# A change to a kernel

A Trainium2 kernel in Tile. Each change is traced through the code before it is run; then its result is given, and at the end why.

## The inputs

From the reference program:

~~~python
D_MODEL = 1024
BATCH = 1
SEQ = 1024
DEPTH = 2
GRID_W = 64
CTX_LEN = 256
N_EVEN = (DEPTH + 1) // 2
N_ODD = DEPTH // 2
DEEPNORM_ALPHA = (2 * DEPTH) ** 0.25
DEEPNORM_BETA = (8 * DEPTH) ** -0.25
LN_EPS = 1e-6
RMS_EPS = 1e-6
LRU_WIDTH = D_MODEL
LRU_HEADS = 16
LRU_HEAD_DIM = LRU_WIDTH // LRU_HEADS
CONV_W = 4
LRU_C = 8.0
FNET_GROUPS = 4
FNET_WIDTH = D_MODEL // 2
FNET_GROUP_DIM = FNET_WIDTH // FNET_GROUPS
MIX0_WIDTH = LRU_WIDTH + FNET_WIDTH
IN0_WIDTH = 2 * MIX0_WIDTH
MLA_HEADS = 16
Q_LORA = 256
KV_LORA = 128
QK_NOPE = 64
QK_ROPE = 32
V_DIM = 64
QK_DIM = QK_NOPE + QK_ROPE
MLA_WIDTH = MLA_HEADS * V_DIM
IN1_WIDTH = Q_LORA + KV_LORA + QK_ROPE + MLA_WIDTH
ROPE_PAIRS = QK_ROPE // 4
ROPE_THETA = 10000.0
ATTN_SCALE = QK_DIM ** -0.5
Q_BLOCK = 128
kernel_name = 'hybrid_rglru_fnet_mla_dit'
_drawn_inputs = setup_inputs
def setup_inputs(seed: int = 0) -> dict:
    key = jax.random.key(seed)
    keys = iter(jax.random.split(key, 40))
    def normal(shape, scale):
        return jax.random.normal(next(keys), shape, jnp.float32) * scale
    D = D_MODEL
    a0 = jax.random.uniform(next(keys), (N_EVEN, 2, LRU_WIDTH), jnp.float32, 0.9, 0.999)
    s = a0 ** (1.0 / LRU_C)
    lru_lambda = jnp.log(s) - jnp.log1p(-s)
    return {
        'x': normal((BATCH, SEQ, D), 1.0),
        'c': normal((BATCH, D), 1.0),
        'ctx': normal((BATCH, CTX_LEN, D), 1.0),
        'c_ctx': normal((D,), 1.0),
        'ada_w': normal((DEPTH, D, 3 * D), D ** -0.5),
        'ada_b': normal((DEPTH, 3 * D), 0.02),
        'ln_g': 1.0 + normal((DEPTH, D), 0.02),
        'ln_b': normal((DEPTH, D), 0.02),
        'w_in_rf': normal((N_EVEN, D, IN0_WIDTH), D ** -0.5),
        'conv_w': normal((N_EVEN, CONV_W, LRU_WIDTH), CONV_W ** -0.5),
        'conv_b': normal((N_EVEN, LRU_WIDTH), 0.02),
        'lru_gate_w': normal((N_EVEN, 2, 2, LRU_HEADS, LRU_HEAD_DIM, LRU_HEAD_DIM), LRU_HEAD_DIM ** -0.5),
        'lru_gate_b': normal((N_EVEN, 2, 2, LRU_WIDTH), 0.02),
        'lru_lambda': lru_lambda,
        'fnet_w': normal((N_EVEN, FNET_GROUPS, FNET_GROUP_DIM, FNET_GROUP_DIM), FNET_GROUP_DIM ** -0.5),
        'fnet_b': normal((N_EVEN, FNET_WIDTH), 0.02),
        'w_out_rf': normal((N_EVEN, MIX0_WIDTH, D), MIX0_WIDTH ** -0.5 * DEEPNORM_BETA),
        'w_in_mla': normal((N_ODD, D, IN1_WIDTH), D ** -0.5),
        'q_norm_g': 1.0 + normal((N_ODD, Q_LORA), 0.02),
        'kv_norm_g': 1.0 + normal((N_ODD, KV_LORA), 0.02),
        'w_uq': normal((N_ODD, Q_LORA, MLA_HEADS * QK_DIM), Q_LORA ** -0.5),
        'w_ukv': normal((N_ODD, KV_LORA, MLA_HEADS * (QK_NOPE + V_DIM)), KV_LORA ** -0.5),
        'w_out_mla': normal((N_ODD, MLA_WIDTH, D), MLA_WIDTH ** -0.5 * DEEPNORM_BETA),
    }
def setup_inputs(seed=0):
    import zlib
    import numpy as np
    out = dict(_drawn_inputs(seed))
    spreads = {}
    factors = {'lru_gate_b': 8.0, 'fnet_b': 8.0, 'q_norm_g': 8.0, 'kv_norm_g': 8.0}
    for name, (base, spread) in spreads.items():
        noise = np.random.default_rng([zlib.crc32(name.encode()), seed]).standard_normal(out[name].shape)
        drawn = base * np.exp(spread * noise) if base else spread * noise
        out[name] = jnp.asarray(drawn.astype(out[name].dtype))
    for name, factor in factors.items():
        out[name] = (out[name] * factor).astype(out[name].dtype)
    return out
~~~

## The kernel

This version passes the check below. Parts that the changes do not touch are left out, as marked.

~~~python
from contextlib import ExitStack
import numpy as np
import concourse.bass as bass
import concourse.tile as tile
from concourse import mybir
F32 = mybir.dt.float32
F32R = mybir.dt.float32r
AF = mybir.ActivationFunctionType
ALU = mybir.AluOpType
AX = mybir.AxisListType
PSUM = bass.MemoryType.PSUM
DRAM = bass.MemoryType.DRAM
P = 128
D = 1024
NC = 256
NL = 1024
T = NC + NL
KT = D // P
NT = T // P
H = 16
ALPHA = 4.0 ** 0.25
SCALE = 96.0 ** -0.5
LN_EPS = 1e-6
RMS_EPS = 1e-6
PB = 4
WA = 6
CH3 = ((0, 512), (512, 512), (1024, 256))
def _body(ctx, tc, ap, out, dbg=None):
    nc = tc.nc
    V, S, G, TE = nc.vector, nc.scalar, nc.gpsimd, nc.tensor
    dbg = dbg or {}
    def load(o, i):
        nc.sync.dma_start(out=o, in_=i)
    def f(x):
        return x.bitcast(F32)
    def pool(name, bufs=1, space=None, side=None):
        st = ExitStack()
        kw = {} if space is None else {"space": space}
        if side:
            kw["side"] = side
        p = st.enter_context(tc.tile_pool(name=name, bufs=bufs, reuse_waits="tile", **kw))
        return p, st.close
    def copy(eng, o, i):
        if eng is S:
            S.copy(out=o, in_=i)
        else:
            eng.tensor_copy(out=o, in_=i)
    def split(hi, lo, src, eh, el):
        copy(eh, hi, src)
        el.tensor_tensor(out=lo, in0=src, in1=f(hi), op=ALU.subtract)
    def mm3(o, lh, ll, rh, rl, start, stop):
        TE.matmul(o, lh, rh, start=start, stop=False)
        TE.matmul(o, lh, rl, start=False, stop=False)
        TE.matmul(o, ll, rh, start=False, stop=stop)
    const, const_c = pool("const")
    dram = ctx.enter_context(tc.tile_pool(name="dram", bufs=1, space=DRAM))
    ident = const.tile([P, P], F32, name="ident")
    load(ident, ap["ident"])
    vec = const.tile([P, ap["vec"].shape[1]], F32, name="vec")
# ... lines 60 to 65 left out
    def vv(n, i=0, w=1):
        return vec[:, off[n] + i : off[n] + i + w]
    lam = vv("lam", 0, 16)
    vpos = const.tile([P, 16], F32, name="vpos")
    vneg = const.tile([P, 16], F32, name="vneg")
    sp_p, sp_c = pool("sp")
    t0 = sp_p.tile([P, 16], F32, name="sp0")
    t1 = sp_p.tile([P, 16], F32, name="sp1")
    t2 = sp_p.tile([P, 16], F32, name="sp2")
    V.tensor_scalar(out=t0, in0=lam, scalar1=-1.0, scalar2=None, op0=ALU.mult)
    V.tensor_tensor(out=t1, in0=lam, in1=t0, op=ALU.min)
    S.activation(out=t1, in_=t1, func=AF.Exp)
    V.tensor_scalar(out=t2, in0=t1, scalar1=2.0, scalar2=None, op0=ALU.add)
    V.reciprocal(out=t2, in_=t2)
    V.tensor_tensor(out=t1, in0=t1, in1=t2, op=ALU.mult)
    V.tensor_tensor(out=t2, in0=t1, in1=t1, op=ALU.mult)
    NS = 8
    V.tensor_scalar(out=vneg, in0=t2, scalar1=2.0 / (2 * NS + 1), scalar2=2.0 / (2 * NS - 1), op0=ALU.mult, op1=ALU.add)
    for k in range(NS - 2, -1, -1):
        V.tensor_tensor(out=vneg, in0=vneg, in1=t2, op=ALU.mult)
        V.tensor_scalar(out=vneg, in0=vneg, scalar1=2.0 / (2 * k + 1), scalar2=None, op0=ALU.add)
    V.tensor_tensor(out=vneg, in0=vneg, in1=t1, op=ALU.mult)
    V.tensor_scalar(out=t0, in0=t0, scalar1=0.0, scalar2=None, op0=ALU.max)
    V.tensor_tensor(out=vpos, in0=vneg, in1=t0, op=ALU.add)
    V.tensor_scalar(out=vneg, in0=vpos, scalar1=-8.0, scalar2=None, op0=ALU.mult)
    V.tensor_scalar(out=vpos, in0=vpos, scalar1=8.0, scalar2=None, op0=ALU.mult)
    sp_c()
    cw = const.tile([P, 512], F32, name="cw")
    sw = const.tile([P, 512], F32, name="sw")
    z_ps, z_psc = pool("z_ps", 2, space=PSUM)
    g_ps, g_psc = pool("g_ps", 2, space=PSUM)
    def gtile(nm):
        return g_ps.tile([P, 512], F32, tag="g", name=nm)
    cond = const.tile([P, KT, 32], F32, name="cond")
    V.memset(cond, 0.0)
    cnd = const.tile([P, KT, 2], F32, name="cnd")
    load(cnd, ap["cond"])
    sgc = const.tile([P, KT, 2], F32, name="sgc")
    S.activation(out=sgc, in_=cnd, func=AF.Sigmoid)
    V.tensor_tensor(out=cond[:, :, 0:2], in0=cnd, in1=sgc, op=ALU.mult)
    mod = const.tile([P, 2, 2, 16], F32, name="mod")
    gate_dr = dram.tile([2, 2, D], F32, name="gate_dr")
    ut_p, ut_c = pool("ut", side="left")
    uh = [ut_p.tile([P, T], F32R, name=f"uh{k}") for k in range(KT)]
    ul = [ut_p.tile([P, T], F32R, name=f"ul{k}") for k in range(KT)]
    w_p, w_c = pool("w0", 2, side="left")
    ada_p, ada_c = pool("ada", side="right")
    def ada_mm(acc, w, kt, start, stop):
        for j in range(4):
            TE.matmul(acc[32 * j : 32 * j + 32, :], cond[:, kt, :], w[:, 512 * j : 512 * j + 512],
                      start=start, stop=stop, tile_position=(0, 32 * j))
    def ada_units(src, row, nm):
        us = []
        for kt in range(KT):
            def u(kt=kt):
                w = aw_p.tile([P, 2048], F32, tag="adaw", name=f"adaw{nm}{kt}")
                load(w, src[kt])
                acc = gtile(f"ada{nm}{kt}")
                ada_mm(acc, w, kt, True, True)
                if kt == 0:
                    V.tensor_copy(out=row, in_=acc)
                else:
                    V.tensor_tensor(out=row, in0=row, in1=acc, op=ALU.add)
            us.append(u)
        return us
    def ada_mod(l, row):
        tr = gtile(f"adatr{l}").rearrange("p (b c) -> p b c", b=4)
        for b in range(4):
            TE.transpose(tr[:, b, :], row[:, P * b : P * b + P], ident)
        bias = vv(f"adab{l}", 0, 16).rearrange("p (j b) -> p j b", b=4)
        for m in range(2):
            V.tensor_tensor(out=mod[:, l, m, :].rearrange("p (j b) -> p j b", b=4),
                            in0=tr.rearrange("p b (j r) -> p j b r", r=32)[:, :, :, m],
                            in1=bias, op=ALU.add)
        V.tensor_scalar(out=mod[:, l, :, 8:16], in0=mod[:, l, :, 8:16], scalar1=1.0, scalar2=None, op0=ALU.add)
    def ada_gate(row):
        gb = ada_p.tile([P, 512], F32, name="adagb")
        load(gb, ap["adab_g"])
        V.tensor_tensor(out=row, in0=row, in1=gb, op=ALU.add)
        for l in range(2):
            for hf in range(2):
                j = 2 * l + hf
                load(gate_dr[l][:, 512 * hf : 512 * hf + 512], row[32 * j : 32 * j + 2, :])
    a0_p, a0_c = pool("adaw0", 8, side="right")
    fw = a0_p.tile([P, 512], F32, bufs=1, name="fw")
    dft = [a0_p.tile([P, P], F32, bufs=1, name=n) for n in ("cosd", "sind")]
    def ada_part(h):
        acc = gtile(f"ada0{h}")
        for kt in range(KT):
            w = a0_p.tile([P, 512], F32, tag="adaw", name=f"adaw0{h}{kt}")
# ... lines 156 to 159 left out
        row = a0_p.tile([P, P], F32, tag="row", bufs=2, name=f"adarow0{h}")
        V.tensor_copy(out=row, in_=acc[:, 0:P])
        tr = gtile(f"adatr0{h}")
# ... lines 163 to 168 left out
        V.tensor_scalar(out=mod[:, 0, :, 8 + 2 * h : 10 + 2 * h], in0=mod[:, 0, :, 8 + 2 * h : 10 + 2 * h],
                        scalar1=1.0, scalar2=None, op0=ALU.add)
    xt_p, xt_c = pool("xt", 3, side="right")
    def u0(kt):
        x = xt_p.tile([P, T], F32, tag="xt", name=f"xt{kt}")
        load(x, ap["x_cm"][:, kt, :])
        for m, (a, b) in ((1, (0, NC)), (0, (NC, T))):
            V.tensor_scalar(out=x[:, a:b], in0=x[:, a:b], scalar1=mod[:, 0, m, 8 + kt : 9 + kt],
                            scalar2=mod[:, 0, m, kt : kt + 1], op0=ALU.mult, op1=ALU.add)
        split(uh[kt], ul[kt], x, S, V)
    def fold_dft():
        load(fw, ap["fw"])
        for d, n, o in zip(dft, ("cosd", "sind"), (cw, sw)):
            load(d, ap[n])
            ps = gtile(f"ps_{n}")
            TE.matmul(ps, d, fw, start=True, stop=True)
            S.copy(out=o, in_=ps)
    row1 = ada_p.tile([P, 512], F32, name="adarow1")
    rowg = ada_p.tile([P, 512], F32, name="adarowg")
    ada_work = ada_units(ap["ada_1"], row1, "m") + [lambda: ada_mod(1, row1)]
    ada_work += ada_units(ap["ada_g"], rowg, "g") + [lambda: ada_gate(rowg)]
    y_dr = dram.tile([12, P, T], F32, name="y_dr")
    def spread(work, n, i):
        return work[len(work) * i // n : len(work) * (i + 1) // n]
    def in0(m, work=()):
        wh, wl = ws.pop(m) if m in ws else w0_load(m)
        z = z_ps.tile([P, 1536], F32, tag="z", name=f"z{m}")
        for kt in range(KT):
            for wi, ui in ((wh, uh), (wh, ul), (wl, uh)):
                for a, n in CH3:
                    TE.matmul(z[:, a : a + n], wi[:, kt, :], ui[kt][:, a : a + n],
                              start=(kt == 0 and ui is uh and wi is wh),
                              stop=(kt == KT - 1 and wi is wl))
            for u in spread(work, KT, kt):
                u()
        return z
    def w0_load(m):
        w = w_p.tile([P, KT, P], F32, tag="w", name=f"w0_{m}")
        load(w, ap["w0"][m])
        wh = w_p.tile([P, KT, P], F32R, tag="wh", name=f"w0h_{m}")
        wl = w_p.tile([P, KT, P], F32R, tag="wl", name=f"w0l_{m}")
        split(wh, wl, w, V, G)
        return wh, wl
    ws = {}
    for h in range(4):
# ... lines 214 to 223 left out
    def silu_gate(m, p, work=()):
        z = in0(12 + m, work)
        sg = p.tile([P, T], F32, tag="sg", name=f"sg{m}")
        S.activation(out=sg, in_=z[:, :T], func=AF.Sigmoid)
        V.tensor_tensor(out=sg, in0=sg, in1=z[:, :T], op=ALU.mult)
        return sg
    def put(m, y):
        load(y_dr[m], y)
    lru, lru_c = pool("lru", side="right")
    def conv(j, work=()):
        z = in0(j, work)
        xc = lru.tile([P, T], F32, tag="xc", bufs=2, name=f"xc{j}")
        S.activation(out=xc, in_=z[:, :T], func=AF.Identity, scale=vv("convw", 4 * j + 1), bias=vv("convb", j))
        for k in (0, 2, 3):
            for s, e in ((0, NC), (NC, T)):
                lo, hi = max(s, s + 1 - k), min(e, e + 1 - k)
                V.scalar_tensor_tensor(out=xc[:, lo:hi], in0=z[:, lo + k - 1 : hi + k - 1],
                                       scalar=vv("convw", 4 * j + k), in1=xc[:, lo:hi], op0=ALU.mult, op1=ALU.add)
        gw = lru.tile([P, 4, P], F32, tag="gw", name=f"gw{j}")
        load(gw, ap["gw"][j])
        gh = lru.tile([P, 4, P], F32R, tag="gh", name=f"gh{j}")
        gl = lru.tile([P, 4, P], F32R, tag="gl", name=f"gl{j}")
        split(gh, gl, gw, V, G)
        xh = lru.tile([P, T], F32R, tag="xh", name=f"xh{j}")
        xl = lru.tile([P, T], F32R, tag="xl", name=f"xl{j}")
        split(xh, xl, xc, V, V)
        return xc, gh, gl, xh, xl
    def lt(nm):
        return lru.tile([P, T], F32, tag="lt", bufs=9, name=nm)
    def gate_units(j, c):
        xc, gh, gl, xh, xl = c
        gt = {}
        us = []
        for d in range(2):
            for g in range(2):
                for a, n in CH3:
                    def u(d=d, g=g, a=a, n=n):
                        if a == 0:
                            gt[d, g] = lt(f"gate{d}{g}_{j}")
                        ps = gtile(f"gps{j}{d}{g}{a}")
                        i = 2 * d + g
                        mm3(ps[:, :n], gh[:, i, :], gl[:, i, :], xh[:, a : a + n], xl[:, a : a + n], True, True)
                        S.activation(out=gt[d, g][:, a : a + n], in_=ps[:, :n], func=AF.Sigmoid, bias=vv("gateb", 4 * j + i))
                    us.append(u)
        return us, gt
    def lru_chain(j, xc, gt):
        hs = []
        th, aa = [], []
        for d in range(2):
            th.append(lt(f"th{d}_{j}"))
            S.activation(out=th[d], in_=gt[d, 0], func=AF.Tanh, scale=vpos[:, 8 * d + j : 8 * d + j + 1])
        for d in range(2):
            aa.append(lt(f"aa{d}_{j}"))
            S.activation(out=aa[d], in_=gt[d, 0], func=AF.Exp, scale=vneg[:, 8 * d + j : 8 * d + j + 1])
        for d in range(2):
            G.tensor_tensor(out=gt[d, 1], in0=gt[d, 1], in1=xc, op=ALU.mult)
        for d in range(2):
            S.activation(out=gt[d, 0], in_=aa[d], func=AF.Square)
            V.scalar_tensor_tensor(out=th[d], in0=gt[d, 0], scalar=1.0, in1=th[d], op0=ALU.add, op1=ALU.mult)
        for d in range(2):
            S.activation(out=th[d], in_=th[d], func=AF.Sqrt)
        for d in range(2):
            r, i, a, t = gt[d, 0], gt[d, 1], aa[d], th[d]
            V.tensor_tensor(out=i, in0=i, in1=t, op=ALU.mult)
            if d == 0:
                V.tensor_tensor_scan(out=r[:, 0:NC], data0=a[:, 0:NC], data1=i[:, 0:NC],
                                     initial=0.0, op0=ALU.mult, op1=ALU.add)
                V.tensor_tensor_scan(out=r[:, NC:T], data0=a[:, NC:T], data1=i[:, NC:T],
                                     initial=r[:, NC - 1 : NC], op0=ALU.mult, op1=ALU.add)
            else:
                c = slice(NC - 1, None, -1)
                l = slice(T - 1, NC - 1, -1)
                V.tensor_tensor_scan(out=r[:, c], data0=a[:, c], data1=i[:, c],
                                     initial=0.0, op0=ALU.mult, op1=ALU.add)
                V.tensor_tensor_scan(out=r[:, l], data0=a[:, l], data1=i[:, l],
                                     initial=r[:, 0:1], op0=ALU.mult, op1=ALU.add)
            hs.append(r)
        G.tensor_tensor(out=hs[0], in0=hs[0], in1=hs[1], op=ALU.add)
        if "hs" in dbg:
            load(dbg["hs"][j], hs[0])
        return hs[0]
    cv = conv(0)
    for j in range(8):
        us, gt = gate_units(j, cv)
        aw1 = spread(ada_work, 8, j)
        nxt = None
        if j + 1 < 8:
            nxt = conv(j + 1, us[:8] + aw1[:1] + us[8:])
            us = []
        if j + 1 < 8:
            h = lru_chain(j, cv[0], gt)
            sg = silu_gate(j, lru, aw1[1:])
        else:
            sg = silu_gate(j, lru, us + aw1)
            h = lru_chain(j, cv[0], gt)
        V.tensor_tensor(out=sg, in0=sg, in1=h, op=ALU.mult)
        put(j, sg)
        cv = nxt
    lru_c()
    aw_c()
# ... lines 324 to 326 left out
    fus = [ft_p.tile([P, T], F32, name=f"fu{i}") for i in range(2)]
    evs = ft_p.tile([P, 640], F32, name="ev")
    ods = ft_p.tile([P, 640], F32, name="od")
    fold = ft_p.tile([P, 4, 256], F32, name="fold")
    tabs = {}
    for n in ("cos_h", "cos_l", "sin_h", "sin_l"):
        t = ft_p.tile([P, 2, 2, 256], F32R, name=n)
        G.dma_start(out=t, in_=ap[n])
        tabs[n] = t
    tc_c = ft_p.tile([P, P], F32, name="cos_c")
    load(tc_c, ap["cos_c"])
    tc_s = ft_p.tile([P, P], F32, name="sin_c")
    load(tc_s, ap["sin_c"])
    alt = ft_p.tile([P, 256 + P], F32, name="alt")
    load(alt, ap["alt"])
    NLH, NCH = NL // 2, NC // 2
    def fourier(g, work=()):
        z = in0(8 + g, work)
        u, ev, od = fus[g % 2], evs, ods
        S.copy(out=u, in_=z[:, :T])
# ... lines 347 to 352 left out
        V.tensor_copy(out=ev[:, 0:1], in_=u[:, 0:1])
# ... lines 354 to 357 left out
        V.tensor_tensor(out=fold[:, 0, 0:1], in0=u[:, NC : NC + 1], in1=u[:, NC + NLH : NC + NLH + 1], op=ALU.add)
        V.tensor_tensor(out=fold[:, 1, 0:1], in0=u[:, NC : NC + 1], in1=u[:, NC + NLH : NC + NLH + 1], op=ALU.subtract)
        V.memset(fold[:, 2:4, 0:1], 0.0)
        mid = ft_p.tile([P, 4], F32, tag="mid", name=f"mid{g}")
        V.tensor_copy(out=mid[:, 0:1], in_=u[:, NCH : NCH + 1])
        V.tensor_copy(out=mid[:, 2:3], in_=ev[:, NCH + 256 : NCH + 257])
        for q, (s, n) in enumerate(((0, NC), (NC, NL))):
            pr = ft_p.tile([P, 2], F32, tag=f"pr{q}", name=f"pr{g}{q}")
# ... lines 366 to 368 left out
        fo = fo_p.tile([P, T], F32, tag=f"fo{g}", name=f"fo{g}")
        al = ft_p.tile([P, 256 + P], F32, tag="al", name=f"al{g}")
        oo = ft_p.tile([P, 256], F32, tag="oo", name=f"oo{g}")
        mo = ft_p.tile([P, 5], F32, tag="mo", name=f"mo{g}")
        cc = ft_p.tile([P, 2 * P], F32, tag="cc", name=f"cc{g}")
        hl = {}
        def channel(n, f0, wt):
            def run():
                aps = gtile(f"aps{g}{n}")
                for i in range(4):
                    TE.matmul(aps[:, P * i : P * i + P], fold[:, f0 + i // 2, P * (i % 2) : P * (i % 2) + P], wt, start=True, stop=True)
                hi = ft_p.tile([P, 512], F32R, tag=f"{n}h", name=f"{n}h{g}")
                lo = ft_p.tile([P, 512], F32R, tag=f"{n}l", name=f"{n}l{g}")
                split(hi, lo, aps, S, V)
                hl[n] = (hi, lo)
            return run
        def small():
            cps = gtile(f"cps{g}")
            TE.matmul(cps[:, 0:P], ev[:, 0:NCH], cg, start=True, stop=True)
            TE.matmul(cps[:, P : 2 * P], od[:, 0:NCH], sgm, start=True, stop=True)
            TE.matmul(cps[:, 2 * P : 2 * P + 4], cg, mid, start=True, stop=True)
            TE.matmul(cps[:, 2 * P + 4 : 2 * P + 5], sgm, od[:, NCH + 256 : NCH + 257], start=True, stop=True)
            V.tensor_copy(out=cc, in_=cps[:, 0 : 2 * P])
            V.tensor_copy(out=mo, in_=cps[:, 2 * P : 2 * P + 5])
            V.tensor_scalar(out=al[:, 0:256], in0=alt[:, 0:256], scalar1=mo[:, 2:3], scalar2=vv("fnetb", g), op0=ALU.mult, op1=ALU.add)
            V.tensor_scalar(out=al[:, 256:], in0=alt[:, 256:], scalar1=mo[:, 0:1], scalar2=vv("fnetb", g), op0=ALU.mult, op1=ALU.add)
            V.tensor_scalar(out=fo[:, NCH : NCH + 1], in0=mo[:, 1:2], scalar1=(NC * P) ** -0.5, scalar2=vv("fnetb", g), op0=ALU.mult, op1=ALU.add)
            V.tensor_scalar(out=fo[:, NC + NLH : NC + NLH + 1], in0=mo[:, 3:4], scalar1=(NL * P) ** -0.5, scalar2=vv("fnetb", g), op0=ALU.mult, op1=ALU.add)
        def ctx_out():
            pc = gtile(f"pc{g}")
            TE.matmul(pc[:, 0:P], cc[:, 0:P], tc_c, start=True, stop=True)
            TE.matmul(pc[:, P : 2 * P], cc[:, P : 2 * P], tc_s, start=True, stop=True)
            V.tensor_tensor(out=al[:, 256:], in0=al[:, 256:], in1=pc[:, 0:P], op=ALU.add)
            V.tensor_tensor(out=fo[:, 0:NCH], in0=al[:, 256:], in1=pc[:, P : 2 * P], op=ALU.subtract)
            V.tensor_tensor(out=fo[:, NC - 1 : NCH : -1], in0=al[:, 257:], in1=pc[:, P + 1 : 2 * P], op=ALU.add)
        def seq(n, tn, nm):
            o = gtile(f"{nm}{g}")
            hi, lo = hl[n]
            for e in range(2):
                for i in range(2):
                    c = slice(256 * e + P * i, 256 * e + P * i + P)
                    mm3(o[:, 256 * e : 256 * e + 256], hi[:, c], lo[:, c],
                        tabs[tn + "_h"][:, e, i, :], tabs[tn + "_l"][:, e, i, :], i == 0, i == 1)
            return o
        pes = {}
        def even():
            pes[0] = seq("a", "cos", "pe")
            V.tensor_tensor(out=al[:, 0:256], in0=al[:, 0:256], in1=pes[0][:, 0:256], op=ALU.add)
        def odd():
            pe, po = pes[0], seq("b", "sin", "po")
            V.tensor_tensor(out=fo[:, NC : NC + NLH : 2], in0=al[:, 0:256], in1=po[:, 0:256], op=ALU.subtract)
            V.tensor_tensor(out=fo[:, T - 2 : NC + NLH : -2], in0=al[:, 1:256], in1=po[:, 1:256], op=ALU.add)
            V.scalar_tensor_tensor(out=oo, in0=alt[:, 0:256], scalar=mo[:, 4:5], in1=po[:, 256:512], op0=ALU.mult, op1=ALU.add)
            V.scalar_tensor_tensor(out=fo[:, NC + 1 : NC + NLH : 2], in0=pe[:, 256:512], scalar=vv("fnetb", g), in1=oo,
                                   op0=ALU.add, op1=ALU.subtract)
            V.scalar_tensor_tensor(out=fo[:, T - 1 : NC + NLH : -2], in0=pe[:, 256:512], scalar=vv("fnetb", g), in1=oo,
                                   op0=ALU.add, op1=ALU.add)
            if "f" in dbg:
                load(dbg["f"][g], fo)
        nop = lambda: None
# ... lines 429 to 435 left out
    for g in range(4):
        sg = silu_gate(8 + g, fo_p, work)
        if g == 0:
            ft_c()
            wo_p, wo_c = pool("wo", 2, side="right")
            woh = [wo_p.tile([P, D], F32R, bufs=1, name=f"woh{k}") for k in range(WA)]
            wol = [wo_p.tile([P, D], F32R, bufs=1, name=f"wol{k}") for k in range(WA)]
            work = []
        V.tensor_tensor(out=sg, in0=sg, in1=fos[g], op=ALU.mult)
        (G if g > 1 else nc.sync).dma_start(out=y_dr[8 + g], in_=sg)
        def wo_load(k):
            r = w_p.tile([P, D], F32, tag="w", name=f"woraw{k}")
            load(r, ap["wo0"][:, k, :])
            split(woh[k], wol[k], r, S, V)
# ... lines 450 to 453 left out
    def y_load(t, p):
        yr = p.tile([P, 8, P], F32, tag="w" if p is w_p else "yr", name=f"yra{t}")
        load(yr, y_dr[0:8].rearrange("k p t -> p k t")[:, :, P * t : P * t + P])
        yh = wo_p.tile([P, 8, P], F32R, tag="yh", name=f"yha{t}")
        yl = wo_p.tile([P, 8, P], F32R, tag="yl", name=f"yla{t}")
        split(yh, yl, yr, S, G)
        ya[t] = (yh, yl)
# ... lines 461 to 468 left out
    nn = [n_p.tile([P, D], F32, name=f"n{t}") for t in range(NT)]
    raw_p, raw_c = pool("raw", 2, side="left")
    for k in range(WA, 12):
        r = raw_p.tile([P, D], F32, tag="raw", name=f"woraw{k}")
        load(r, ap["wo0"][:, k, :])
        woh.append(raw_p.tile([P, D], F32R, bufs=1, name=f"woh{k}"))
        wol.append(raw_p.tile([P, D], F32R, bufs=1, name=f"wol{k}"))
        split(woh[k], wol[k], r, S, V)
    gbc = [raw_p.tile([P, D], F32, bufs=1, name=f"gbc{m}") for m in range(2)]
    epsl = const.tile([P, 1], F32, name="epsl")
    V.memset(epsl, LN_EPS)
    y_ps, y_psc = pool("y_ps", 2, space=PSUM)
    n_dr = dram.tile([8, P, D], F32, name="n_dr")
    def layer_norm(h, o, p, nm):
        st = p.tile([P, 2, 6], F32, tag="st", name=f"st{nm}")
        for i in range(2):
            V.bn_stats(out=st[:, i, :], in_=h[:, 512 * i : 512 * i + 512])
        mv = p.tile([P, 2], F32, tag="mv", name=f"mv{nm}")
        V.bn_aggr(out=mv, in_=st.rearrange("p a b -> p (a b)"))
        rs = p.tile([P, 1], F32, tag="rs", name=f"rs{nm}")
        S.activation(out=rs, in_=mv[:, 1:2], func=AF.Sqrt, bias=epsl)
        V.reciprocal(out=rs, in_=rs)
        V.tensor_scalar(out=o, in0=h, scalar1=mv[:, 0:1], scalar2=rs, op0=ALU.subtract, op1=ALU.mult)
    for t in range(NT):
# ... lines 493 to 495 left out
        yr = raw_p.tile([P, 4, P], F32, tag="yrb", bufs=1, name=f"yrb{t}")
        load(yr, y_dr[8:12].rearrange("k p t -> p k t")[:, :, P * t : P * t + P])
        yh = raw_p.tile([P, 4, P], F32R, tag="yh", name=f"yhb{t}")
        yl = raw_p.tile([P, 4, P], F32R, tag="yl", name=f"ylb{t}")
        split(yh, yl, yr, S, G)
        yhs, yls = ya.pop(t)
        yh = [yhs[:, k, :] for k in range(8)] + [yh[:, k, :] for k in range(4)]
# ... lines 503 to 506 left out
        x = raw_p.tile([P, D], F32, tag="xr", name=f"xr{t}")
        load(x, ap["x_tm"][t])
        ps = y_ps.tile([P, D], F32, tag="y", name=f"y{t}")
        for k in range(12):
            for a, b in ((yh, woh), (yh, wol), (yl, woh)):
                for hf in range(2):
                    TE.matmul(ps[:, 512 * hf : 512 * hf + 512], a[k], b[k][:, 512 * hf : 512 * hf + 512],
                              start=(k == 0 and a is yh and b is woh), stop=(k == 11 and a is yl))
        h = raw_p.tile([P, D], F32, tag="h", bufs=1, name=f"h{t}")
        V.tensor_tensor(out=h, in0=gbc[m], in1=ps, op=ALU.mult)
        V.scalar_tensor_tensor(out=h, in0=x, scalar=ALPHA, in1=h, op0=ALU.mult, op1=ALU.add)
# ... lines 518 to 523 left out
    f1 = const.tile([P, 2, 2, 8], F32, name="f1")
    for m in range(2):
        V.tensor_tensor(out=f1[:, m, 0, :], in0=vv("lng", 0, 8), in1=mod[:, 1, m, 8:16], op=ALU.mult)
        V.tensor_tensor(out=f1[:, m, 1, :], in0=vv("lnb", 0, 8), in1=mod[:, 1, m, 8:16], op=ALU.mult)
        V.tensor_tensor(out=f1[:, m, 1, :], in0=f1[:, m, 1, :], in1=mod[:, 1, m, 0:8], op=ALU.add)
    sg_dr = dram.tile([8, P, NL], F32, name="sg_dr")
    o_dr = dram.tile([8, P, NL], F32, name="o_dr")
    lat_p, lat_c = pool("lat", side="right")
    qnh = [lat_p.tile([P, NL], F32R, name=f"qnh{k}") for k in range(2)]
    qnl = [lat_p.tile([P, NL], F32R, name=f"qnl{k}") for k in range(2)]
    kvh = lat_p.tile([P, T], F32R, name="kvh")
    kvl = lat_p.tile([P, T], F32R, name="kvl")
    u1_p, u1_c = pool("u1", side="right")
    kr_t = u1_p.tile([96, T], F32, name="kr_t")
    u1h = [u1_p.tile([P, NL], F32R, name=f"u1h{k}") for k in range(KT)]
    u1l = [u1_p.tile([P, NL], F32R, name=f"u1l{k}") for k in range(KT)]
    ub_p, ub_c = pool("ub", 4, side="right")
    def ub(nm):
        return ub_p.tile([P, 1024], F32R, tag="ub", name=nm)
    uchs = [ub(f"uch{i}").rearrange("p (k t) -> p k t", k=4) for i in range(2)]
    ucls = [ub(f"ucl{i}").rearrange("p (k t) -> p k t", k=4) for i in range(2)]
    uch = [uchs[k // 4][:, k % 4, :] for k in range(KT)]
    ucl = [ucls[k // 4][:, k % 4, :] for k in range(KT)]
    wgs = {}
    def wg_load(m, el):
        w = ub_p.tile([P, KT, P], F32, tag="wg", bufs=1, name=f"wg{m}")
        load(w, ap["w1g"][m])
        wh = ub(f"wgh{m}").rearrange("p (k c) -> p k c", k=KT)
        wl = ub(f"wgl{m}").rearrange("p (k c) -> p k c", k=KT)
        split(wh, wl, w, V, el)
        wgs[m] = (wh, wl)
    e_p, e_c = pool("e", 2, side="right")
    w1h = e_p.tile([P, KT, 416], F32R, bufs=1, name="w1h")
    w1l = e_p.tile([P, KT, 416], F32R, bufs=1, name="w1l")
    for k in range(KT):
        w1 = e_p.tile([P, 416], F32, tag="w1", bufs=4, name=f"w1_{k}")
        load(w1, ap["w1s"][:, k, :])
        split(w1h[:, k, :], w1l[:, k, :], w1, S if k % 2 else V, V if k % 2 else G)
    rope_c = e_p.tile([P, 8, 32], F32, bufs=1, name="rope_c")
    rope_s = e_p.tile([P, 8, 32], F32, bufs=1, name="rope_s")
    load(rope_c, ap["ropec_tm"])
    load(rope_s, ap["ropes_tm"])
    e_ps, e_psc = pool("e_ps", 2, space=PSUM)
    epsr = const.tile([P, 1], F32, name="epsr")
    V.memset(epsr, RMS_EPS)
    def u1_group(t0, nt):
        m = 1 if t0 < 2 else 0
        for k in range(KT):
            ps = e_ps.tile([P, 512], F32, tag="tr", bufs=3, name=f"tr{t0}{k}")
            n = P * nt
            for i in range(nt):
                TE.transpose(ps[:, P * i : P * i + P], nn[t0 + i][:, P * k : P * k + P], ident)
            tmp = e_p.tile([P, 512], F32, tag="u1f", bufs=3, name=f"u1f{t0}{k}")
            S.activation(out=tmp[:, :n], in_=ps[:, :n], func=AF.Identity,
                         scale=f1[:, m, 0, k : k + 1], bias=f1[:, m, 1, k : k + 1])
            if m:
                split(uch[k], ucl[k], tmp[:, :n], V, G)
            else:
                c = slice(P * (t0 - 2), P * (t0 - 2) + n)
                split(u1h[k][:, c], u1l[k][:, c], tmp[:, :n], V, G if k % 2 else V)
    qks = {}
    def in1(t):
        ps = e_ps.tile([P, 512], F32, tag="in1", name=f"in1_{t}")
        c0 = 0 if t >= 2 else 256 - 32
        for k in range(KT):
            if t < 2:
                a, b, tk = uch[k], ucl[k], slice(P * t, P * t + P)
            else:
                a, b, tk = u1h[k], u1l[k], slice(P * (t - 2), P * (t - 2) + P)
            mm3(ps[:, c0:416], a[:, tk], b[:, tk], w1h[:, k, c0:], w1l[:, k, c0:], k == 0, k == KT - 1)
        qk = e_p.tile([P, 416], F32, tag="qk", name=f"qk{t}")
        st = e_p.tile([P, 2, 6], F32, tag="st", name=f"rst{t}")
        mv = e_p.tile([P, 2, 2], F32, tag="mv", name=f"rmv{t}")
        rs = e_p.tile([P, 2], F32, tag="rs", name=f"rrs{t}")
        parts = ((0, 0, 256), (1, 256, 384)) if t >= 2 else ((1, 256, 384),)
        for i, a, b in parts:
            V.bn_stats(out=st[:, i, :], in_=ps[:, a:b])
            V.bn_aggr(out=mv[:, i, :], in_=st[:, i, :])
            V.scalar_tensor_tensor(out=rs[:, i : i + 1], in0=mv[:, i, 0:1], scalar=mv[:, i, 0:1], in1=mv[:, i, 1:2],
                                   op0=ALU.mult, op1=ALU.add)
        i0 = parts[0][0]
        S.activation(out=rs[:, i0:2], in_=rs[:, i0:2], func=AF.Sqrt, bias=epsr)
        V.reciprocal(out=rs[:, i0:2], in_=rs[:, i0:2])
        for i, a, b in parts:
            V.tensor_scalar(out=qk[:, a:b], in0=ps[:, a:b], scalar1=rs[:, i : i + 1], scalar2=None, op0=ALU.mult)
        if t < 2:
            V.tensor_copy(out=qk[:, 384:416], in_=ps[:, 384:416])
        else:
            kr = e_p.tile([P, 32], F32, tag="kr", name=f"kr{t}")
            V.tensor_copy(out=kr, in_=ps[:, 384:416])
            t1 = e_p.tile([P, 32], F32, tag="krt", name=f"krt{t}")
            k4 = kr.rearrange("p (a h r) -> p a h r", a=2, h=2)
            t4 = t1.rearrange("p (a h r) -> p a h r", a=2, h=2)
            s4 = rope_s[:, t - 2, :].rearrange("p (a h r) -> p a h r", a=2, h=2)
            for hf in range(2):
                G.tensor_tensor(out=t4[:, :, hf, :], in0=k4[:, :, 1 - hf, :], in1=s4[:, :, hf, :], op=ALU.mult)
            G.tensor_tensor(out=kr, in0=kr, in1=rope_c[:, t - 2, :], op=ALU.mult)
            G.tensor_tensor(out=qk[:, 384:416], in0=kr, in1=t1, op=ALU.add)
        qks[t] = qk
    def trq(t):
        qk = qks.pop(t)
        pt = e_ps.tile([P, 512], F32, tag="trq", name=f"trq{t}")
        tk = slice(P * t, P * t + P)
        if t >= 2:
            tl = slice(P * (t - 2), P * (t - 2) + P)
            for i in range(2):
                TE.transpose(pt[:, P * i : P * i + P], qk[:, P * i : P * i + P], ident)
        TE.transpose(pt[:, 256:384], qk[:, 256:384], ident)
        TE.transpose(pt[0:96, 384:512], qk[:, 320:416], ident)
        if t >= 2:
            for i in range(2):
                split(qnh[i][:, tl], qnl[i][:, tl], pt[:, P * i : P * i + P], S, V)
        split(kvh[:, tk], kvl[:, tk], pt[:, 256:384], S, V)
        S.copy(out=kr_t[64:96, tk], in_=pt[64:96, 384:512])
    u1_group(0, 2)
    u1_group(2, 4)
    for t in range(NT):
        if t == 4:
            u1_group(6, 4)
        if t == 6:
            wg_load(0, G)
# ... lines 645 to 650 left out
    e_psc()
    s_ps, s_psc = pool("s_ps", 4, space=PSUM)
    m_ps, m_psc = pool("m_ps", 2, space=PSUM)
    Qh, Ql, Kh, Kl = {}, {}, {}, {}
    def slots(p, i0):
        for i in (i0, i0 + 1):
            Qh[i] = p.tile([97, NL], F32R, name=f"Qh{i}")
            Ql[i] = p.tile([96, NL], F32R, name=f"Ql{i}")
            Kh[i] = p.tile([97, T], F32R, name=f"Kh{i}")
            Kl[i] = p.tile([96, T], F32R, name=f"Kl{i}")
            if i == 0:
                for t in range(NT):
                    G.tensor_copy(out=Kh[0][96:97, P * t : P * t + P], in_=one)
                S.copy(out=Kh[0][64:96, :], in_=kr_t[64:96, :])
                V.tensor_tensor(out=Kl[0][64:96, :], in0=kr_t[64:96, :], in1=f(Kh[0])[64:96, :], op=ALU.subtract)
            else:
                e = G if i == 1 else V
                e.tensor_copy(out=Kh[i][64:97, :], in_=f(Kh[0])[64:97, :])
                e.tensor_copy(out=Kl[i][64:96, :], in_=f(Kl[0])[64:96, :])
    pr_p, pr_c = pool("prep", side="left")
    one = pr_p.tile([1, P], F32, name="one")
    V.memset(one, 1.0)
    vt = {0: pr_p.tile([P, NT, 256], F32, name="v_even")}
# ... lines 674 to 676 left out
    def prep_quad(q):
        w = pr_p.tile([P, 2, 3, P], F32, tag="wq", name=f"wq{q}")
        load(w, ap["wq"][q])
        wh = pr_p.tile([P, 2, 3, P], F32R, tag="wqh", name=f"wqh{q}")
        wl = pr_p.tile([P, 2, 3, P], F32R, tag="wql", name=f"wql{q}")
        u = pr_p.tile([P, 512], F32, tag="wk", name=f"wk{q}")
        load(u, ap["wkv"][q])
        kh = pr_p.tile([P, 512], F32R, tag="wkh", name=f"wkh{q}")
        kl = pr_p.tile([P, 512], F32R, tag="wkl", name=f"wkl{q}")
        roth = pr_p.tile([P, NL], F32R, tag="roth", name=f"roth{q}")
        rotl = pr_p.tile([P, NL], F32R, tag="rotl", name=f"rotl{q}")
        quad[q] = [wh, wl, kh, kl, roth, rotl, None]
        def weights():
            for k in range(2):
                V.tensor_scalar(out=w[:, k, :, :], in0=w[:, k, :, :], scalar1=vv("qng", k), scalar2=None, op0=ALU.mult)
            split(wh, wl, w, V, G)
            V.tensor_scalar(out=u, in0=u, scalar1=vv("kvng"), scalar2=None, op0=ALU.mult)
            split(kh, kl, u, V, G)
        st = {}
        def ra(hf):
            def run():
                c = slice(512 * hf, 512 * hf + 512)
                pa = m_ps.tile([P, 512], F32, tag="m", name=f"pra{q}{hf}")
                for k in range(2):
                    mm3(pa, wh[:, k, 2, :], wl[:, k, 2, :], qnh[k][:, c], qnl[k][:, c], k == 0, k == 1)
                rc = pr_p.tile([P, 512], F32, tag="rc", name=f"rc{q}{hf}")
                load(rc, ap["ropec_cm"][:, c])
                rs = pr_p.tile([P, 512], F32, tag="rs", name=f"rs{q}{hf}")
                load(rs, ap["ropes_cm"][:, c])
                st[hf] = pr_p.tile([P, 512], F32, tag="rot", name=f"rot{q}{hf}")
# ... lines 707 to 713 left out
    def prep_v(q):
        kh, kl = quad[q][2:4]
        def run(t):
            def r():
                quad[q][6] = vt[q % 2]
                pv = m_ps.tile([P, 512], F32, tag="m", name=f"pv{q}{t}")
                for i in range(2):
                    c = slice(P * (t + i), P * (t + i) + P)
                    mm3(pv[:, 256 * i : 256 * i + 256], kvh[:, c], kvl[:, c], kh[:, 256:512], kl[:, 256:512], True, True)
                S.copy(out=quad[q][6][:, t : t + 2, :].rearrange("p a b -> p (a b)"), in_=pv)
            return r
        return [(run(t), 0.8) for t in range(0, NT, 2)]
    def prep_pair(p):
        q, i = divmod(p, 2)
        wh, wl, kh, kl, roth, rotl, v = quad[q]
        sl = [2 * (p % 2), 2 * (p % 2) + 1]
        def qn(hf):
            def run():
                c = slice(512 * hf, 512 * hf + 512)
                pq = m_ps.tile([P, 512], F32, tag="m", name=f"pq{p}{hf}")
                for k in range(2):
                    mm3(pq, wh[:, k, i, :], wl[:, k, i, :], qnh[k][:, c], qnl[k][:, c], k == 0, k == 1)
                for a in range(2):
                    split(Qh[sl[a]][0:64, c], Ql[sl[a]][0:64, c], pq[64 * a : 64 * a + 64, :], S, V)
            return run
        def qr():
            for a in range(2):
                g = slice(64 * i + 32 * a, 64 * i + 32 * a + 32)
                V.tensor_copy(out=Qh[sl[a]][64:96, :], in_=f(roth)[g, :])
                V.tensor_copy(out=Ql[sl[a]][64:96, :], in_=f(rotl)[g, :])
        def kn(a0, n):
            def run():
                pk = m_ps.tile([P, 512], F32, tag="m", name=f"pk{p}{a0}")
                mm3(pk[:, :n], kh[:, P * i : P * i + P], kl[:, P * i : P * i + P], kvh[:, a0 : a0 + n], kvl[:, a0 : a0 + n], True, True)
                for a in range(2):
                    split(Kh[sl[a]][0:64, a0 : a0 + n], Kl[sl[a]][0:64, a0 : a0 + n], pk[64 * a : 64 * a + 64, :n], S, V)
            return run
        return [(kn(a0, n), 1.3) for a0, n in CH3] + [(qn(0), 1.5), (qr, 2.2), (qn(1), 1.5)]
    def max_pass(p):
        nm = pr_p.tile([P, 2, 8], F32, tag="nm", bufs=2, name=f"nm{p}")
        def unit(a, t):
            def run():
                s = 2 * (p % 2) + a
                m3 = pr_p.tile([P, 3], F32, tag="m3", bufs=3, name=f"m3{p}{a}{t}")
                for i, (a0, n) in enumerate(CH3):
                    ps = m_ps.tile([P, 512], F32, tag="m", name=f"mx{p}{a}{t}{i}")
                    TE.matmul(ps[:, :n], Qh[s][0:96, P * t : P * t + P], Kh[s][0:96, a0 : a0 + n], start=True, stop=True)
                    V.tensor_reduce(out=m3[:, i : i + 1], in_=ps[:, :n], axis=AX.X, op=ALU.max)
                V.tensor_reduce(out=nm[:, a, t : t + 1], in_=m3, axis=AX.X, op=ALU.max)
            return run
        def rows():
            pt = m_ps.tile([P, 512], F32, tag="m", name=f"mt{p}")
            TE.transpose(pt[0:16, 0:P], nm.rearrange("p a t -> p (a t)"), ident)
            row = pr_p.tile([16, P], F32R, tag="mrow", name=f"mrow{p}")
            V.tensor_scalar(out=row, in0=pt[0:16, 0:P], scalar1=-1.0, scalar2=None, op0=ALU.mult)
            for a in range(2):
                s = 2 * (p % 2) + a
                G.dma_start(out=Qh[s][96:97, :], in_=row[8 * a : 8 * a + 8, :])
        return [(unit(a, t), 2.0) for t in range(8) for a in range(2)] + [(rows, 0.5)]
    wait = [(lambda: None, 0.0)] * 4
    work = prep_quad(0)
    work = work[:1] + wait + work[1:] + prep_pair(0) + max_pass(0) + prep_v(0)
    step = 0
    for m in range(8):
        if m + 1 < 8:
            wg_load(m + 1, G)
        wh, wl = wgs.pop(m)
        for q in range(2):
            ps = s_ps.tile([P, 512], F32, tag="s", name=f"in1g{m}{q}")
            c = slice(512 * q, 512 * q + 512)
            for k in range(KT):
                mm3(ps, wh[:, k, :], wl[:, k, :], u1h[k][:, c], u1l[k][:, c], k == 0, k == KT - 1)
                for u, _ in spread(work, 128, step):
                    u()
                step += 1
            sg = eg_p.tile([P, 512], F32, tag="sg1", name=f"sg1_{m}{q}")
            S.activation(out=sg, in_=ps, func=AF.Sigmoid)
            V.tensor_tensor(out=sg, in0=sg, in1=ps, op=ALU.mult)
            load(sg_dr[m][:, c], sg)
    eg_c()
    ub_c()
    u1_c()
    at, at_c = pool("at", side="right")
    o_ps, o_psc = pool("o_ps", 1, space=PSUM)
    slots(at, 2)
    ones = at.tile([P, 64], F32, name="ones")
    V.memset(ones, 1.0)
    def attend(p, hf, kt, st):
# ... lines 802 to 804 left out
        if kt == 0:
            st["sg"] = at.tile([P, 512], F32, tag="sgt", bufs=2, name=f"sgt{p}{hf}")
            load(st["sg"], sg_dr[p][:, c])
            st["o"] = o_ps.tile([P, 512], F32, tag="o", name=f"po{p}{hf}")
            st["ra"] = [at.tile([P, 512], F32, tag=f"ra{a}", bufs=2, name=f"ra{p}{hf}{a}") for a in range(2)]
            st["e"] = []
        es = []
        for a in range(2):
            s = 2 * (p % 2) + a
            ps = s_ps.tile([P, 512], F32, tag="s", name=f"s{p}{hf}{kt}{a}")
# ... lines 815 to 817 left out
            e = at.tile([P, 512], F32, tag=f"p{a}", bufs=PB, name=f"p{p}{hf}{kt}{a}")
            S.activation(out=e, in_=ps, func=AF.Exp, scale=SCALE)
            es.append(e)
            if kt:
                ra = st["ra"][a]
                G.tensor_tensor(out=ra, in0=st["e"][0][a] if kt == 1 else ra, in1=e, op=ALU.add)
        st["e"].append(es)
        def pv(k):
            for a in range(2):
                TE.matmul(st["o"][64 * a : 64 * a + 64, :], quad[q][6][:, k, 128 * i + 64 * a : 128 * i + 64 * a + 64],
                          st["e"][k][a], start=(k == 0), stop=(k == NT - 1), tile_position=(0, 64 * a))
        if kt:
            pv(kt - 1)
        if kt == NT - 1:
            pv(kt)
            st["osb"] = at.tile([P, 512], F32, tag="osb", bufs=2, name=f"osb{p}{hf}")
            S.copy(out=st["osb"], in_=st["o"])
    def finish(p, hf, st):
        c = slice(512 * hf, 512 * hf + 512)
        def rows():
            st["rp"] = o_ps.tile([P, 512], F32, tag="r", name=f"rp{p}{hf}")
            for a in range(2):
                TE.matmul(st["rp"][64 * a : 64 * a + 64, :], ones, st["ra"][a], start=True, stop=True, tile_position=(0, 64 * a))
            st["ri"] = at.tile([P, 512], F32, tag="ri", name=f"ri{p}{hf}")
            V.tensor_tensor(out=st["sg"], in0=st["sg"], in1=st["osb"], op=ALU.mult)
        def piece(b):
            def run():
                d = slice(P * b, P * b + P)
                V.reciprocal(out=st["ri"][:, d], in_=st["rp"][:, d])
            return run
        def last():
            V.tensor_tensor(out=st["sg"], in0=st["ri"], in1=st["sg"], op=ALU.mult)
            load(o_dr[p][:, c], st["sg"])
        return [rows] + [piece(b) for b in range(4)] + [last]
    vt[1] = at.tile([P, NT, 256], F32, name="v_odd")
    tail = []
    for p in range(8):
# ... lines 855 to 867 left out
        else:
            pr_c()
            f1_p, f1_c = pool("fin1", 2, side="left")
            w1o = [f1_p.tile([P, D], F32R, bufs=1, name=f"w1oh{k}") for k in range(8)]
            w1p = [f1_p.tile([P, D], F32R, bufs=1, name=f"w1ol{k}") for k in range(8)]
            g1 = at.tile([P, D], F32, name="g1bc")
            def wo1_load(k):
                def run():
                    if k == 0:
                        load(g1, gate_dr[1][0:1, :].to_broadcast([P, D]))
                    r = f1_p.tile([P, D], F32, tag="raw", name=f"w1oraw{k}")
                    load(r, ap["wo1"][:, k, :])
                    V.tensor_tensor(out=r, in0=r, in1=g1, op=ALU.mult)
                    split(w1o[k], w1p[k], r, V, V)
                return run
            for k in range(8):
# ... lines 884 to 886 left out
        for hf in range(2):
# ... lines 888 to 903 left out
    ln1 = fp.tile([P, 2, D], F32, bufs=1, name="ln1")
    ln0 = fp.tile([P, 2, D], F32, bufs=1, name="ln0")
    f_ps, f_psc = pool("f_ps", 3, space=PSUM)
    for t in range(8):
        orw = f1_p.tile([P, 8, P], F32, tag="raw", name=f"orw{t}")
        load(orw, o_dr.rearrange("k p t -> p k t")[:, :, P * t : P * t + P])
        op = f1_p if t == 0 else fp
        oh = op.tile([P, 8, P], F32R, tag="oh", bufs=1 if t == 0 else 2, name=f"oh{t}")
        ol = op.tile([P, 8, P], F32R, tag="ol", bufs=1 if t == 0 else 2, name=f"ol{t}")
        split(oh, ol, orw, S, V)
        x = fp.tile([P, D], F32, tag="hres", name=f"hres{t}")
# ... lines 915 to 917 left out
        G.tensor_tensor(out=x, in0=x, in1=ln0[:, 0, :], op=ALU.mult)
        G.tensor_tensor(out=x, in0=x, in1=ln0[:, 1, :], op=ALU.add)
        if t == 0:
            load(ln1, ap["lnw1"].to_broadcast([P, 2, D]))
        ps = f_ps.tile([P, D], F32, tag="y", name=f"yf{t}")
        h = fp.tile([P, D], F32, tag="h", name=f"hf{t}")
        st = fp.tile([P, 2, 6], F32, tag="st", name=f"stb{t}")
# ... lines 925 to 934 left out
        mv = fp.tile([P, 2], F32, tag="mv", name=f"mvb{t}")
        V.bn_aggr(out=mv, in_=st.rearrange("p a b -> p (a b)"))
        rs = fp.tile([P, 1], F32, tag="rs", name=f"rsb{t}")
        S.activation(out=rs, in_=mv[:, 1:2], func=AF.Sqrt, bias=epsl)
        V.reciprocal(out=rs, in_=rs)
        for hf in range(2):
# ... lines 941 to 949 left out
VEC = (("lam", 16), ("adab0", 16), ("adab1", 16), ("convw", 32), ("convb", 8), ("gateb", 32), ("fnetb", 4),
       ("lng", 8), ("lnb", 8), ("qng", 2), ("kvng", 1))
def _round12(x):
    b = np.ascontiguousarray(x, np.float32).view(np.uint32).astype(np.uint64)
    b = (b + 0x7FF + ((b >> 12) & 1)) & 0xFFFFF000
    return b.astype(np.uint32).view(np.float32)
def _constants():
# ... lines 957 to 960 left out
    def seq(n):
        i = np.arange(n // 2)
        ph = 2 * np.pi * ((i[:, None] * i[None, :]) % n) / n
        s = (n * P) ** -0.5
        return np.cos(ph) * s, np.sin(ph) * s
# ... lines 966 to 973 left out
    c["alt"] = np.tile(alt.astype(np.float32), (P, 1))
# ... lines 975 to 982 left out
    c["ropec_cm"] = np.ascontiguousarray(np.tile(rc.T, (4, 1)))
    c["ropes_cm"] = np.ascontiguousarray(np.tile(rs.T, (4, 1)))
# ... lines 985 to 988 left out
    def cm(v):
        return np.asarray(v).reshape(-1, P).T
# ... lines 991 to 1034 left out
def kernel(**inputs):
# ... lines 1036 to 1040 left out
    for n, v in arrays.items():
        feed[f"in_{n}"] = v
        aps[n] = nc.dram_tensor(f"in_{n}", v.shape, mybir.dt.from_np(v.dtype), kind="ExternalInput").ap()
    out = nc.dram_tensor("out_0", (1, NL, D), F32, kind="ExternalOutput").ap()
# ... lines 1045 to 1049 left out
~~~

## The check

Each version is built for the chip and then run in the instruction-level simulator with its race detector on. The run must end, and the outputs must be finite and agree with the reference within bounds. A version can fail by a data race, a semaphore race, a deadlock, NaN or inf, wrong values, a read of memory that it has not written, or a refusal by the build. The simulator fills memory that was never written with NaN and refuses most reads of bytes that still belong to an earlier tile. Tile gives a tile its slot at its first write; tiles of one tag take their slots in the order in which the code first writes them, while other ready work may be reordered; a deadlock over slots is found when the kernel is built. The race detector takes semaphore waits and drains, with what follows from them, as order. Queue order serves between TensorE's matmuls and transposes, except in the row-tile case below; on another engine it does not order a compute instruction's write after an earlier compute instruction's read, whatever the distance. It also counts as data races, when nothing orders them, two engines on one PSUM bank and 32-partition quadrant, reads included; two matmuls from different row tiles of one tiling mode into one bank and quadrant; and two Pool instructions in which different Q7 cores both read or both write the same 16 partitions, the cores being counted from each operand's start partition. A wait on an engine's compute instruction covers its earlier compute instructions. Most reads of SBUF or PSUM bytes last written under another tensor's name are refused, padding included.

## Change 1, to the kernel above

~~~diff
--- before.py
+++ after.py
@@ -24,6 +24,8 @@
 RMS_EPS = 1e-6
 PB = 4
 WA = 6
+MB = 4
+SB = 3
 CH3 = ((0, 512), (512, 512), (1024, 256))
 def _body(ctx, tc, ap, out, dbg=None):
     nc = tc.nc
@@ -221,9 +223,10 @@
     xt_c()
     a0_c()
     aw_p, aw_c = pool("adaw", 1, side="right")
+    lru = None
     def silu_gate(m, p, work=()):
         z = in0(12 + m, work)
-        sg = p.tile([P, T], F32, tag="sg", name=f"sg{m}")
+        sg = p.tile([P, T], F32, tag="sg", bufs=2 if p is lru else 1, name=f"sg{m}")
         S.activation(out=sg, in_=z[:, :T], func=AF.Sigmoid)
         V.tensor_tensor(out=sg, in0=sg, in1=z[:, :T], op=ALU.mult)
         return sg
@@ -302,19 +305,20 @@
         if "hs" in dbg:
             load(dbg["hs"][j], hs[0])
         return hs[0]
+    aw1 = spread(ada_work, 8, 0)
     cv = conv(0)
+    sg0 = silu_gate(0, lru, aw1[1:])
+    nop = lambda: None
     for j in range(8):
         us, gt = gate_units(j, cv)
-        aw1 = spread(ada_work, 8, j)
-        nxt = None
-        if j + 1 < 8:
-            nxt = conv(j + 1, us[:8] + aw1[:1] + us[8:])
-            us = []
-        if j + 1 < 8:
+        a1 = spread(ada_work, 8, j) if j else aw1[:1]
+        if j < 7:
+            pad = [nop] * 8 if j == 1 else []
+            nxt = conv(j + 1, pad + us[:8] + a1[:1] + us[8:])
             h = lru_chain(j, cv[0], gt)
-            sg = silu_gate(j, lru, aw1[1:])
+            sg = silu_gate(j, lru, a1[1:]) if j else sg0
         else:
-            sg = silu_gate(j, lru, us + aw1)
+            sg = silu_gate(j, lru, us + a1)
             h = lru_chain(j, cv[0], gt)
         V.tensor_tensor(out=sg, in0=sg, in1=h, op=ALU.mult)
         put(j, sg)
@@ -545,12 +549,12 @@
     uch = [uchs[k // 4][:, k % 4, :] for k in range(KT)]
     ucl = [ucls[k // 4][:, k % 4, :] for k in range(KT)]
     wgs = {}
-    def wg_load(m, el):
+    def wg_load(m, eh, el):
         w = ub_p.tile([P, KT, P], F32, tag="wg", bufs=1, name=f"wg{m}")
         load(w, ap["w1g"][m])
         wh = ub(f"wgh{m}").rearrange("p (k c) -> p k c", k=KT)
         wl = ub(f"wgl{m}").rearrange("p (k c) -> p k c", k=KT)
-        split(wh, wl, w, V, el)
+        split(wh, wl, w, eh, el)
         wgs[m] = (wh, wl)
     e_p, e_c = pool("e", 2, side="right")
     w1h = e_p.tile([P, KT, 416], F32R, bufs=1, name="w1h")
@@ -564,12 +568,13 @@
     load(rope_c, ap["ropec_tm"])
     load(rope_s, ap["ropes_tm"])
     e_ps, e_psc = pool("e_ps", 2, space=PSUM)
+    t_ps, t_psc = pool("t_ps", 4, space=PSUM)
     epsr = const.tile([P, 1], F32, name="epsr")
     V.memset(epsr, RMS_EPS)
     def u1_group(t0, nt):
         m = 1 if t0 < 2 else 0
         for k in range(KT):
-            ps = e_ps.tile([P, 512], F32, tag="tr", bufs=3, name=f"tr{t0}{k}")
+            ps = t_ps.tile([P, 512], F32, tag="tr", name=f"tr{t0}{k}")
             n = P * nt
             for i in range(nt):
                 TE.transpose(ps[:, P * i : P * i + P], nn[t0 + i][:, P * k : P * k + P], ident)
@@ -577,7 +582,7 @@
             S.activation(out=tmp[:, :n], in_=ps[:, :n], func=AF.Identity,
                          scale=f1[:, m, 0, k : k + 1], bias=f1[:, m, 1, k : k + 1])
             if m:
-                split(uch[k], ucl[k], tmp[:, :n], V, G)
+                split(uch[k], ucl[k], tmp[:, :n], V, V)
             else:
                 c = slice(P * (t0 - 2), P * (t0 - 2) + n)
                 split(u1h[k][:, c], u1l[k][:, c], tmp[:, :n], V, G if k % 2 else V)
@@ -641,16 +646,17 @@
         if t == 4:
             u1_group(6, 4)
         if t == 6:
-            wg_load(0, G)
+            wg_load(0, G, G)
         in1(t)
         if t:
             trq(t - 1)
     trq(NT - 1)
     e_c()
     n_c()
+    t_psc()
     e_psc()
-    s_ps, s_psc = pool("s_ps", 4, space=PSUM)
-    m_ps, m_psc = pool("m_ps", 2, space=PSUM)
+    s_ps, s_psc = pool("s_ps", SB, space=PSUM)
+    m_ps, m_psc = pool("m_ps", MB, space=PSUM)
     Qh, Ql, Kh, Kl = {}, {}, {}, {}
     def slots(p, i0):
         for i in (i0, i0 + 1):
@@ -776,7 +782,7 @@
     step = 0
     for m in range(8):
         if m + 1 < 8:
-            wg_load(m + 1, G)
+            wg_load(m + 1, G if m == 0 else S, G)
         wh, wl = wgs.pop(m)
         for q in range(2):
             ps = s_ps.tile([P, 512], F32, tag="s", name=f"in1g{m}{q}")
@@ -835,7 +841,7 @@
     def finish(p, hf, st):
         c = slice(512 * hf, 512 * hf + 512)
         def rows():
-            st["rp"] = o_ps.tile([P, 512], F32, tag="r", name=f"rp{p}{hf}")
+            st["rp"] = m_ps.tile([P, 512], F32, tag="m", name=f"rp{p}{hf}")
             for a in range(2):
                 TE.matmul(st["rp"][64 * a : 64 * a + 64, :], ones, st["ra"][a], start=True, stop=True, tile_position=(0, 64 * a))
             st["ri"] = at.tile([P, 512], F32, tag="ri", name=f"ri{p}{hf}")
~~~

### Trace

1. The hunks, in the diff's order.
- Constants `MB = 4` and `SB = 3`: PSUM pool depths, used later.
- `lru = None` and `bufs=2 if p is lru else 1`: tag "sg" in the pools passed to `silu_gate`; SBUF only.
- LRU loop: `aw1` is taken before the loop, `sg0` is built there, `a1` replaces the per-trip `aw1`, and a pad of eight nops is used at j = 1. This touches z and g PSUM tiles, "adaw", `row1`, "sg".
- `wg_load(m, eh, el)`: the engine of the high copy becomes an argument; tags "wg" and "ub".
- `t_ps` pool of 4 banks for "tr", taken out of `e_ps`; `split(uch..., V, V)`.
- `wg_load(0, G, G)`, `t_psc()`, and `s_ps` / `m_ps` depths 3 and 4.
- `wg_load(m + 1, G if m == 0 else S, G)`.
- `rp` moves from `o_ps` tag "r" to `m_ps` tag "m".

2. `lru = None`: does `p is lru` see None at call time? `silu_gate` is a closure of `_body`, and `lru, lru_c = pool("lru", side="right")` rebinds the same local before the first printed call. In the LRU phase `p is lru` is true, so bufs is 2. In the fourier phase `p` is `fo_p`, so bufs is 1; the depth of `fo_p` is in left-out lines and cannot be compared. The extra slot costs T * 4 = 5120 bytes per partition in "lru". The total cannot be formed from the printed lines.

3. Slots of "sg". Writes come in the order sg0, sg1, ..., sg7. sg0 is written before the loop and released after `put(0, sg)` at the end of trip 0. sg1 is written in trip 1 and takes the other slot, and sg2 needs sg0's release, which is already in the code before it. No circular wait forms here.

4. The work lists. `ada_work` is `ada_units(ap["ada_1"], row1, "m")` (8 units), one `ada_mod(1, row1)`, 8 gate units and one `ada_gate`: 18 items. `spread(work, n, i)` gives `work[18*i//8 : 18*(i+1)//8]`. Trip 0 gets items 0 and 1, trip 1 gets 2 and 3, trip 2 gets 4 and 5, trip 3 gets 6 to 8, and trip 7 gets 15 to 17. So `aw1` = [unit kt=0, unit kt=1]. Coverage is complete: item 1 goes to `sg0`, item 0 to `a1` at j = 0, and the remainder to j = 1 to 7.

5. Is the order within trip 0 still kept? Before the change, `conv(1, us[:8] + aw1[:1] + us[8:])` ran item 0, and the later `silu_gate(0, lru, aw1[1:])` ran item 1. After it, the code reads:
`cv = conv(0)`
`sg0 = silu_gate(0, lru, aw1[1:])`
and only inside the loop `a1 = ... aw1[:1]` followed by `conv(j + 1, pad + us[:8] + a1[:1] + us[8:])`. So item 1 is traced first and item 0 afterwards.

6. Do the two items commute? The unit is:
`if kt == 0: V.tensor_copy(out=row, in_=acc)`
`else: V.tensor_tensor(out=row, in0=row, in1=acc, op=ALU.add)`.
Item 0 initialises `row1` and item 1 adds into it. In `in0`, with a one-item list, `spread(work, 8, kt)` is empty for kt 0 to 6 and holds the item at kt = 7 (1*7//8 = 0, 1*8//8 = 1). Thus unit kt=1 is really called in `silu_gate(0, ...)`, after the last matmuls of z12, with `in0=row` being `row1`.

7. Does something else write `row1` earlier? `row1 = ada_p.tile([P, 512], F32, name="adarow1")` carries no memset, and its printed users are `ada_units` and `ada_mod(1, row1)`. `ada_mod` is item 8, far later. `ada_part` uses its own "row" tile of `a0_p`. `conv(0)` is called with no work. No printed line writes `row1` before this add. Tile keeps dependencies as traced, so the later copy is a write after this add and is not moved ahead of it.

8. What the add meets: its own `in0` is the tile's first access, whose slot is assigned at this very write. The bytes have never been written under the name adarow1. `ada_p` is the first printed right-side pool, so the bytes most likely hold the simulator's NaN fill; under either history the read is of unwritten or foreign bytes. All 128 partitions and 512 columns are read.

9. Would it wash out? Unit kt=0 then copies over `row1` and discards the sum, so the NaN itself does not travel on. The final `row1` would hold units 0 and 2 to 7, with unit 1 lost, which makes `mod[:, 1]` wrong. The refused read precedes that wrong value.

10. PSUM banks. `e_ps` previously held "tr" 3, "in1" 2 and "trq" 2, which is 7 of 8. The Trainium skill's PSUM page gives 8 banks of 2 KiB. Now "in1" 2 + "trq" 2 + "tr" 4 = 8. Any printed earlier pool (z 6, g 2, y 4 banks) would have overflowed beside the 7, so all must already be closed, and 8 fit. Close order `t_psc()` then `e_psc()` mirrors the opening.

11. Attention phase: `s_ps` 3 + `m_ps` 4 + `o_ps` "o" 1 = 8; before it was 4 + 2 + 2 = 8. `rp` takes one "m" slot from `rows` until the fourth `piece`. Units such as `max_pass` allocate and drain their own "m" tile inside one unit, leaving three slots beside it. Interleaving lies in left-out lines, so the deepest hold is not fully visible, but the printed users do not wait on `rp`.

12. Engines: `wg_load` with G or S copies SBUF to SBUF, so GpSimd meets no PSUM operand. `split(uch..., V, V)` reads `tmp`, in SBUF. Both are legal, and Tile places the waits. "ub" still has four slots, taken in unchanged order.

13. The pad at j = 1 makes the list 8 + 8 + 1 + 4 = 21 items; `us` keeps its order and every gate unit is still issued before `lru_chain(1)`. That closes the pad.

14. Forecast: the reversed pair in step 5 is certain on every schedule. The add for kt=1 reads `row1` before anything wrote it, and it is met before the wrong modulation values of step 9. NaN being reported on the way (E) or wrong values (F) are the nearest alternatives if that read is not itself refused. The expected first failure is a read of unwritten memory.

Verdict before the run: it reads memory that it has not written, or goes out of bounds (chance of passing: 3 in 100).

### Result

The version read memory that it had not written, or went out of bounds.

~~~text
RuntimeError: Attempt to read data for sbuf tensor adarow1_151 (id: 38) accessed memory that's uninitialized
~~~

## Trying a fix

Steps 5, 6 and 8 found this: `adarow1_151` is `row1`, and the uninitialized access is the add of unit kt=1. One repair is to trace kt=0 first. Swapping the two slices keeps the early `sg0` and its one ada unit; later trips already keep order.

~~~diff
--- before.py
+++ after.py
@@ -308,9 +308,9 @@
     aw1 = spread(ada_work, 8, 0)
     cv = conv(0)
-    sg0 = silu_gate(0, lru, aw1[1:])
+    sg0 = silu_gate(0, lru, aw1[:1])
     nop = lambda: None
     for j in range(8):
         us, gt = gate_units(j, cv)
-        a1 = spread(ada_work, 8, j) if j else aw1[:1]
+        a1 = spread(ada_work, 8, j) if j else aw1[1:]
         if j < 7:
             pad = [nop] * 8 if j == 1 else []
~~~

The copy into `row1` is now traced inside `silu_gate(0, ...)` and the kt=1 add inside `conv(1, ...)`, so all 18 items run once and in order. Tile counts and depths are unchanged, and the failing version already got through the build, so slots and space should hold. The remaining risk is a fault later in the run that the early stop hid, such as in the shared "m" banks or the moved splits; none is visible in the printed lines. Chance of passing: 91 in 100.

The patched version passed the check.

The pass confirms that the order of the two units was the fault and shows no second one in the simulator; the patched version was not run on a chip. The swap cures it and gives up nothing: `sg0` is still built before the loop, with one ada unit beside it. Moving both units into trip 0 would mend it too, but leave `sg0` without ada work. The pass does not prove the other hunks singly.

## Why change 1 failed

The rule that decides is the check's: most reads of SBUF bytes that nothing has written are refused, and this add's is one of them. Tile takes dependencies in the order traced, so it cannot put a later initialising copy ahead of an add.

Before the change, `conv(j + 1, us[:8] + aw1[:1] + us[8:])` stood ahead of `silu_gate(j, lru, aw1[1:])`. On a chip the `kt == 1` product would be lost to the later copy, and layer 1's modulation would be wrong.

The trace in hindsight. Steps 5 to 8 decided it, and the message settles step 14's doubt whether the read would be refused.

The counts of steps 4, 10, 11 and 13 hold: 18 items in `ada_work`, 21 in the padded list of trip 1, and 8 banks in both PSUM phases.

Step 8's "most likely" on the right-side bytes was a guess, and step 11 rested on left-out lines. The patched version kept the four banks of `t_ps`, `MB = 4` and `SB = 3` and ran to the end, which bears out steps 10 and 11 as far as one passing run can.

To carry over. When a change moves or reorders slices of a list of work units that share an accumulator, check that the unit which initialises it is still traced before every unit that adds to it.
